# A change to a kernel

A Trainium2 kernel in raw Bass. Each change is traced through the code before it is run; then its result is given, and at the end why.

## The inputs

From the reference program:

~~~python
D_MODEL = 1024
BATCH = 1
SEQ = 256
DEPTH = 2
D_MIX = D_MODEL
MLA_HEADS = 8
NOPE_DIM = 64
ROPE_DIM = 32
V_DIM = 64
QK_DIM = NOPE_DIM + ROPE_DIM
Q_RANK = 256
KV_RANK = 128
MLA_WIDTH = MLA_HEADS * V_DIM
LRU_WIDTH = D_MIX - MLA_WIDTH
LRU_BLOCKS = 8
LRU_BLOCK = LRU_WIDTH // LRU_BLOCKS
CONV_WIDTH = 4
LRU_C = 8.0
IN_SPLITS = (Q_RANK, Q_RANK + KV_RANK, Q_RANK + KV_RANK + ROPE_DIM,
             Q_RANK + KV_RANK + ROPE_DIM + LRU_WIDTH)
IN_COLS = Q_RANK + KV_RANK + ROPE_DIM + 2 * LRU_WIDTH
D_FF = 2816
N_EXPERTS = 8
TOP_K = 2
D_FF_EXPERT = 3584
N_DENSE = (DEPTH + 1) // 2
N_MOE = DEPTH // 2
ROPE_THETA = 10000.0
Q_BLOCK = 128
EPS = 1e-6
kernel_name = "hymba_mla_rglru_moe_adaln_trunk"
~~~

The reference program's inputs, by name, type and shape:

~~~text
x: float32 [1, 256, 1024]
c: float32 [1, 1024]
positions: int32 [1, 256]
w_ada: float32 [2, 2, 1024, 3072]
b_ada: float32 [2, 2, 3072]
norm_gain: float32 [2, 2, 1024]
w_in: float32 [2, 1024, 1440]
latent_gain: float32 [2, 384]
w_q_up: float32 [2, 256, 768]
w_kv_up: float32 [2, 128, 1024]
q_gain: float32 [2, 96]
k_gain: float32 [2, 96]
conv_w: float32 [2, 4, 512]
conv_b: float32 [2, 512]
w_a: float32 [2, 8, 64, 64]
b_a: float32 [2, 512]
w_x: float32 [2, 8, 64, 64]
b_x: float32 [2, 512]
lru_lambda: float32 [2, 512]
out_gain: float32 [2, 1024]
w_out: float32 [2, 1024, 1024]
ffn_w_gate: float32 [1, 1024, 2816]
ffn_w_up: float32 [1, 1024, 2816]
ffn_w_down: float32 [1, 2816, 1024]
router_w: float32 [1, 1024, 8]
moe_w_gate: float32 [1, 8, 1024, 3584]
moe_w_up: float32 [1, 8, 1024, 3584]
moe_w_down: float32 [1, 8, 3584, 1024]
~~~

## The kernel

This version passes the check below. Parts that the changes do not touch are left out, as marked.

~~~python
from contextlib import ExitStack
import numpy as np
import concourse.bass as bass
from concourse import mybir
from concourse.alu_op_type import AluOpType as ALU
F32 = mybir.dt.float32
F32R = mybir.dt.float32r
I32 = mybir.dt.int32
U32 = mybir.dt.uint32
ACT = mybir.ActivationFunctionType
AX = mybir.AxisListType.X
P = 128
# ... lines 13 to 19 left out
SPLITS = 3
# ... lines 21 to 25 left out
def trunk(nc, x_in, c_in, pos_in, w_ada, b_ada, norm_gain, w_in, latent_gain, w_q_up, w_kv_up, q_gain, k_gain,
          conv_w, conv_b, w_a, b_a, w_x, b_x, lru_lambda, out_gain, w_out, ffn_gate, ffn_up, ffn_down,
          router_w, moe_gate, moe_up, moe_down, out):
    _, SEQ, D = x_in.shape
# ... lines 30 to 42 left out
    D_FF = ffn_gate.shape[2]
# ... lines 44 to 46 left out
    NT = SEQ // P
    KD = D // P
    LT = LRU // P
    FW = FT * P
    CHUNKS = D_FF // FW
# ... lines 52 to 57 left out
    with ExitStack() as ctx:
# ... lines 59 to 65 left out
        def sem(name):
            if name not in sems:
                sems[name] = ctx.enter_context(nc.semaphore(name))
            return sems[name]
        ps = ctx.enter_context(nc.psum_tensor("ps", [P, 8, 512], F32))
        PIECE = KD * EW
        HALFP = PIECE // 2
        arena = sb("arena", SLOTS * PIECE)
        CELL = 3 * D
        CELLS = SLOTS * PIECE // CELL
# ... lines 76 to 78 left out
        hT, hTr = (v[:, :].rearrange("p (k n) -> p k n", k=KD) for v in two_views("hT", KD * SEQ))
# ... lines 80 to 88 left out
        colB = sb("colB", 96)
        adav = sb("adav", 4 * 24)[:, :].rearrange("p (a n) -> p a n", a=4)
        adaA = sb("adaA", 4 * KD)[:, :].rearrange("p (a n) -> p a n", a=4)
# ... lines 92 to 103 left out
        wh = splitr[:, 0:SPLITS * HALFP].rearrange("p (s n) -> p s n", s=SPLITS)
        wl = splitr[:, SPLITS * HALFP:].rearrange("p (s n) -> p s n", s=SPLITS)
# ... lines 106 to 114 left out
        xn = part(F, 0, NT, D)
# ... lines 116 to 147 left out
        mT = hT
        ygT = hT
# ... lines 150 to 154 left out
        hh = part(tokensr, 0, KD, SEQ)
        hl = hTr
# ... lines 157 to 161 left out
        hnat = part(F, 0, NT, D)
# ... lines 163 to 168 left out
        yh = part(tokensr, 2 * KD * P, D)
        yl = part(Fr, 2048, D)
        w_tok = rs[:, 32:34]
        w_slot = rs[:, 34:35]
        rowbuf = part(work, 12800, 512)
# ... lines 174 to 176 left out
        ynat = hT[:, 0:KD // 2, :].rearrange("p k n -> p (k n)")
        moe_gate_acc = part(tokens, 2 * D, D)
        moe_gate_bias = tokens[0:1, 0:D]
        gate_row = hT[:, KD // 2:KD, :].rearrange("p k n -> p (k n)")
# ... lines 181 to 186 left out
        SPLIT0, TOKENS = CELLS, CELLS + 2 * SPLITS * HALFP // CELL
        def place(cell, cols):
            if cell < CELLS:
                return arena[:, cell * CELL:cell * CELL + cols]
            if cell < TOKENS:
                return split[:, (cell - SPLIT0) * CELL:(cell - SPLIT0) * CELL + cols]
            return tokens[:, 0:cols]
        units = [("g", 0), ("u", 0)]
        for c in range(1, CHUNKS):
            units += [("g", c), ("u", c), ("d", c - 1)]
# ... lines 197 to 211 stand in the diff
        STEPS += [("gate", 1, k) for k in range(KD)] + [("ada", 2, k) for k in range(KD)]
        STEPS += [("ada", 3, k) for k in range(KD)]
        step = {name: n + 1 for n, name in enumerate(STEPS)}
        late = [("gate", 1, i, None, [("ada_step", step["ada", 1, KD - 1])] if i == 0 else [])
                for i in range(3)]
        late += [("bias", 1, 0, None, [("x_new", NT)])]
        late += [("ada", 2, k, (0, 1, 2, 1, 2, 1, 2, 1)[k],
                  [("ada_step", step["gate", 1, KD - 1] if k == 0 else step["gate", 1, 5] if k < 3 else
                    step["ada", 2, k - 2])]) for k in range(KD)]
        ffn = [("ffn", 0, c, WORK0 + 2 * (c % 3),
                [("f_lo", units.index(("d", c - 3)) + 1)] if c >= 3 else
                ([("o_ps", 2), ("rec", 1)], [], [("wout_done", 5)])[c]) for c in range(CHUNKS)]
        fills += ffn
        last_unit2 = units.index(("d", 8)) + 1
        fills += [
            ("win", 1, 1, 7, [("f_lo", last_unit2)]),
            ("win", 1, 3, 8, []),
            ("win", 1, 2, 2, [("ada_step", step["ada", 2, 6])]),
            ("win", 1, 0, 1, [("ada_step", step["ada", 2, 7])]),
            ("ada", 3, 0, 3, [("f_lo", units.index(("d", 9)) + 1)]),
            ("ada", 3, 1, 4, []),
            ("bias", 2, 0, None, [("f_wused", 3 * CHUNKS)]),
            ("ada", 3, 2, 12, []),
            ("ada", 3, 3, 9, []),
            ("ada", 3, 4, 5, []),
            ("ada", 3, 5, 6, []),
            ("ada", 3, 6, 10, []),
            ("ada", 3, 7, 0, [("grow_ps", 3)]),
            ("small", 1, 0, None, [("wbd_zero", 2)]),
            ("wout", 1, 0, 9, [("ada_step", step["ada", 3, 3])]),
            ("wout", 1, 1, 10, [("ada_step", step["ada", 3, 6])]),
            ("wout", 1, 2, 12, []),
# ... lines 244 to 251 left out
        for i in range(SLOTS):
            fills.append(("moe", 0, i, None, {0: [("rec_ps", 4)], 2: [("rec", 2)], 3: [("rg_ps", 4)], 5: [("wout_done", 13)]}.get(i, [])))
        n_dma = {"ada": 1, "win": 1, "wout": 1, "small": 6}
        landed, total = {}, {}
        for kind, a, i, cell, _ in fills:
# ... lines 257 to 259 left out
        for kind, a, i, cell, _ in late:
            if kind == "ada":
                total["late", cell] = total.get(("late", cell), 0) + 16
                landed[kind, a, i] = (cell, total["late", cell])
        def fill_sem(cell):
            return sem("small_in" if cell is None else f"place{cell}_in")
        def late_sem(cell):
            return sem(f"late{cell}_in")
        def wait_fill(eng, kind, a, i):
            cell, value = landed[kind, a, i]
            eng.wait_ge(late_sem(cell) if (kind, a) == ("ada", 2) else fill_sem(cell), value)
            return cell
        def ada_cols(a):
            return 2 * D if a < 2 else 3 * D
        ffn_gate_bias = place(0, CELL)[0:1, 2 * D:]
        ffn_parts = part(hT.rearrange("p k n -> p (k n)"), 0, NT, 2, 512)
# ... lines 276 to 282 stand in the diff
            k0, n, cell, at = GATE[a][i]
            return (part(place(cell, CELL)[:, at:at + n * D], 0, n, D),
                    w_ada[0, a, k0 * P:(k0 + n) * P, 2 * D:].rearrange("(k p) n -> p k n", p=P))
        def unit(kind, c):
            at = (WORK0 + 2 * (c % 3)) * CELL + "gud".index(kind) * HALFP
            return arena[:, at:at + HALFP]
# ... lines 289 to 310 left out
        def _(sp):
            sp.dma_start(x[:, :, :], x_in[0].rearrange("(t p) d -> p t d", p=P)).then_inc(sem("x_in"), 16)
            def piece(i, e):
# ... lines 314 to 316 left out
                if kind == "d":
                    src = moe_down[0, es, c * EW:(c + 1) * EW, :].rearrange("e (f p) n -> p (e f) n", p=P)
                    dst = part(arena, at, EFT, D)
# ... lines 320 to 324 left out
            for n, (kind, a, i, cell, waits) in enumerate(fills):
# ... lines 326 to 332 left out
                if kind == "ffn":
                    f = slice(i * FW, (i + 1) * FW)
                    for u, src, dims in (("g", ffn_gate[0][:, f].rearrange("(k p) f -> p k f", p=P), (KD, FW)),
                                         ("u", ffn_up[0][:, f].rearrange("(k p) f -> p k f", p=P), (KD, FW)),
                                         ("d", ffn_down[0][f, :].rearrange("(f p) n -> p f n", p=P), (FT, D))):
                        sp.dma_start(part(unit(u, i), 0, *dims), src).then_inc(sem(f"ffn_{u}{i % 3}_in"), 16)
                    continue
                s = fill_sem(cell)
                if kind == "ada":
                    w = ada_cols(a)
                    sp.dma_start(place(cell, w), w_ada[a // 2, a % 2, i * P:(i + 1) * P, 0:w]).then_inc(s, 16)
# ... lines 344 to 358 left out
                else:
                    sp.dma_start(wq, w_q_up[a].rearrange("(k p) n -> p k n", p=P)).then_inc(s, 16)
                    sp.dma_start(wkv, w_kv_up[a]).then_inc(s, 16)
                    for g, w in enumerate((w_a, w_x)):
                        pair = w[a].rearrange("(i two) r c -> two r i c", two=2)
                        for two in range(2):
                            r = slice(64 * two, 64 * two + 64)
# ... lines 366 to 386 left out
        def _(pool):
# ... lines 388 to 395 left out
            for i, f in enumerate(inv_freq):
# ... lines 397 to 404 left out
            g.iota(iota[:, :], pattern=[[1, SEQ + 1]], base=0, channel_multiplier=0,
                   allow_small_or_imprecise_dtypes=True).then_inc(sem("consts"), 1)
# ... lines 407 to 413 stand in the diff
                    pool.wait_ge(sem("setup"), 2)
                g.memset(wbd[:, 0, :, :], 0.0).then_inc(sem("g2"), 1)
# ... lines 416 to 420 left out
                if l == 0:
                    for kind, a, k, cell, waits in late:
                        for name, value in waits:
                            pool.wait_ge(sem(name), value)
                        if kind == "gate":
# ... lines 426 to 428 left out
                        if kind == "bias":
                            g.dma_start(ffn_gate_bias, b_ada[0, 1, 2 * D:].unsqueeze(0))\
                                .then_inc(sem("late_bias_in"), 16)
                            continue
                        g.dma_start(place(cell, 3 * D), w_ada[a // 2, a % 2, k * P:(k + 1) * P, :])\
                            .then_inc(late_sem(cell), 16)
            pool.wait_ge(sem("ada_red"), 4)
            g.dma_start(moe_gate_bias, b_ada[1, 1, 2 * D:].unsqueeze(0)).then_inc(sem("late_bias_in"), 16)
# ... lines 437 to 442 left out
        def _(pe):
            mm = nc.tensor.matmul
            tr = nc.tensor.transpose
            def ada_rows(k):
                w = place(wait_fill(pe, "ada", 0, k), 2 * D)
# ... lines 448 to 450 left out
                last.then_inc(sem("ada_row"), 1)
# ... lines 452 to 455 left out
            def ada_columns(acc, js, bank, last_step):
                pe.wait_ge(sem("ada_step"), last_step)
                for j in js:
                    last = mm(ps[:, bank, j:j + 96], acc[:, j * P:(j + 1) * P], ones[:, 0:96],
                              start=True, stop=True)
# ... lines 461 to 483 stand in the diff
                    last = tr(ps[:, tile_bank(n, t) + j // 4, (j % 4) * P:(j % 4 + 1) * P], xn[:, t, j * P:(j + 1) * P],
                              ident[:, :])
                last.then_inc(sem("xT_ps"), 1)
            def tile_ready(n, t):
                pe.wait_ge(sem("hT_act"), tile_count(n, t))
                pe.wait_ge(sem("hT_dve"), tile_count(n, t))
            def mixer(l):
                if l == 0:
                    pe.wait_ge(sem("cpad"), 2)
# ... lines 493 to 504 stand in the diff
                    gate_row_sums(place(0, CELL)[:, 2 * D:], 6)
                    tile_transposes(2, 1)
# ... lines 507 to 509 left out
                def win(k, a, b):
                    return parts[k // 2][:, k % 2, a:b]
                def latents(t, k):
                    return mm(ps[:, 4 + t, 0:LAT], hT[:, k, t * P:(t + 1) * P], win(k, 0, LAT),
                              start=(k == 0), stop=(k == KD - 1), skip_group_check=True)
                def recurrent(which, k):
                    b0 = (6, 0)[which]
                    for i in range(LT):
                        c0 = LAT + which * LRU + i * P
                        last = mm(ps[:, b0 + i // 2, (i % 2) * SEQ:(i % 2 + 1) * SEQ], win(k, c0, c0 + P),
                                  hT[:, k, :], start=(k == 0 and i % 2 == 0), stop=(k == KD - 1),
                                  skip_group_check=True)
                    return last
                for i in range(4):
                    parts.append(part(place(wait_fill(pe, "win", l, i), 2 * IN_COLS), 0, 2, IN_COLS))
# ... lines 525 to 534 left out
                    if i == 3:
                        last.then_inc(sem("rec_ps"), 1)
# ... lines 537 to 539 left out
                        for c in range(3):
                            for t in range(NT):
                                last = tr(ps[:, 2 + c // 2, (c % 2) * SEQ + t * P:(c % 2) * SEQ + (t + 1) * P],
# ... lines 543 to 546 left out
                    if l == 0 and i == 2:
                        pe.wait_ge(sem("ada_step"), step["gate", 0, KD - 1])
                        gate_row_sums(gacc, 2)
                last.then_inc(sem("rec_ps"), 1)
                pe.wait_ge(sem("cT"), l + 1)
                wait_fill(pe, "small", l, 0)
                for t, (bq, bk) in enumerate(((4, 2), (6, 0))):
# ... lines 554 to 610 left out
                for h in range(H):
                    last = tr(ps[:, 4 + h // 4, (h % 4) * P:(h % 4 + 1) * P], s0[:, h, :], ident[:, :])
                last.then_inc(sem("pT_ps"), 1)
                for half, b0 in ((0, 6), (1, 0)):
                    pe.wait_ge(sem("p"), 3 * l + 2 + half)
                    for kt in range(NT):
                        for h in range(4 * half, 4 * half + 4):
                            last = tr(ps[:, b0 + kt, (h % 4) * P:(h % 4 + 1) * P], s1[:, h, kt * P:(kt + 1) * P],
# ... lines 619 to 624 left out
                last.then_inc(sem("o_ps"), 1)
# ... lines 626 to 630 left out
                        for kt in range(NT):
                            last = mm(ps[:, 7, h * V:(h + 1) * V], PT[:, 1 + kt, h, :], v_sb[:, kt, h * V:(h + 1) * V],
                                      start=(kt == 0), stop=(kt == NT - 1))
# ... lines 634 to 641 stand in the diff
                        last = tr(ps[:, i // 2, (i % 2) * SEQ + t * P:(i % 2) * SEQ + (t + 1) * P],
# ... lines 643 to 651 stand in the diff
                        last = mm(ps[:, bank, :], mT[:, k, t * P:(t + 1) * P],
                                  parts[k // 3][:, k % 3, half * 512:(half + 1) * 512], start=(k == k0),
                                  stop=(k == k0 + LT - 1))
                    last.then_inc(sem("wout_done"), 1)
                pe.wait_ge(sem("mT_a"), 2 * l + 1)
# ... lines 657 to 664 stand in the diff
                    for i in range(LT):
                        last = mm(ps[:, 3, t:t + 1], la[:, i, t * P:(t + 1) * P], ones[:, 0:1],
                                  start=(i == 0), stop=(i == LT - 1))
                last.then_inc(sem("rss_ps"), 1)
                pe.wait_ge(sem("mT_a"), 2 * l + 2)
                for t in range(NT):
                    for half in range(2):
                        if t == 1 and half == 1:
# ... lines 673 to 679 stand in the diff
                    mm(out_, h, xl, start=False, stop=False, skip_group_check=True)
                    return mm(out_, lo, xh, start=False, stop=last_, skip_group_check=True)
                def down_triple(out_, xh, xl, at, first, last_):
                    b, c0 = at
                    h, lo = wh[:, b, c0:c0 + 512], wl[:, b, c0:c0 + 512]
# ... lines 685 to 687 left out
                for n, (kind, c) in enumerate(units):
                    if n == len(units) - 1:
# ... lines 690 to 692 left out
                        ada_reduce(place(0, 3 * D), 2 * KD, 0, step["ada", 2, KD - 1])
                    pe.wait_ge(sem("f_lo"), n + 1)
                    if kind == "d":
                        pe.wait_ge(sem("fl"), c + 1)
                        for t in range(NT):
                            for half in range(2):
                                for f in range(FT):
                                    fs = slice(f * SEQ + t * P, f * SEQ + (t + 1) * P)
                                    last = down_triple(ps[:, 4 + 2 * t + half, :], fh[:, c % 2, fs], fl[:, c % 2, fs],
                                                       (n % SPLITS, f * D + half * 512), c == 0 and f == 0,
                                                       c == CHUNKS - 1 and f == FT - 1)
                                if c == CHUNKS - 1 and (t, half) != (NT - 1, 1):
# ... lines 705 to 707 left out
                    if kind == "g" and c >= 2:
                        pe.wait_ge(sem("f_hid"), c - 1)
# ... lines 710 to 716 stand in the diff
            def experts():
                def logits(t):
                    for k in range(KD):
                        last = mm(ps[:, 2 + t, 0:NE], hT[:, k, t * P:(t + 1) * P], rw[:, k, :],
                                  start=(k == 0), stop=(k == KD - 1))
                    last.then_inc(sem("lg_ps"), 1)
                tile_transposes(3, 0)
# ... lines 724 to 727 left out
                tile_transposes(3, 1)
# ... lines 729 to 733 left out
                for t in range(NT):
                    for j in range(KD):
                        last = tr(ps[:, 4 + 2 * t + j // 4, (j % 4) * P:(j % 4 + 1) * P], hT[:, j, t * P:(t + 1) * P],
# ... lines 737 to 838 left out
            tr(ps[:, 0, P:P + 96], rowsB[0:96, :], ident[0:96, 0:96]).then_inc(sem("cols_ps"), 1)
# ... lines 840 to 847 left out
        def _(act):
# ... lines 849 to 859 left out
            for i, v in enumerate((q_gain, k_gain)):
# ... lines 861 to 863 left out
            for l in range(DEPTH):
                for i, v in enumerate((q_gain, k_gain)):
# ... lines 866 to 869 left out
            A(cact[:, :], colA[:, C0:C0 + KD], ACT.Tanh, scale=0.5).then_inc(sem("a_set"), 1)
            A(m2ls[:, :], colA[:, LM:LM + 8], ACT.Abs).then_inc(sem("a_set"), 1)
            act.wait_ge(sem("a_set"), 2)
            A(m2ls[:, :], m2ls[:, :], ACT.Exp, scale=-1.0).then_inc(sem("a_set"), 1)
# ... lines 874 to 876 left out
            A(identr[:, :], ident[:, :], ACT.Copy).then_inc(sem("a_set"), 1)
            A(maskr, mask, ACT.Copy).then_inc(sem("a_set"), 1)
# ... lines 879 to 883 left out
            def evacuate_tile(n, t):
                act.wait_ge(sem("xT_ps"), tile_count(n, t))
                act.wait_ge(sem("mod"), n + 1)
                for j in range(KD // 2):
# ... lines 888 to 916 stand in the diff
                for t in range(NT):
                    act.wait_ge(sem("cn"), 2 * l + t + 1)
                    for i, (a, b) in enumerate(((0, Q_RANK), (Q_RANK, RAW), (RAW, LAT))):
                        last = A(sq[:, t, a:b], cn[:, t, a:b], ACT.Square, scale=float((b - a) ** -0.5),
# ... lines 921 to 924 left out
                act.wait_ge(sem("rec_ps"), 2 * l + 1)
                A(xp[:, :, TAPS - 1:], bank2(6).rearrange("p (i n) -> p i n", i=LT), ACT.Copy).then_inc(sem("xp"), 1)
                act.wait_ge(sem("xp"), l + 1)
                for i in range(LT):
                    last = A(lx[:, i, :], xp[:, i, 0:SEQ], ACT.Identity, bias=colA[:, CB + 4 * l + i:CB + 4 * l + i + 1],
                             scale=colA[:, CW + 16 * l + i:CW + 16 * l + i + 1])
                last.then_inc(sem("tap0"), 1)
                act.wait_ge(sem("rec_ps"), 2 * l + 2)
                A(gr, bank2(0).rearrange("p (i n) -> p i n", i=LT), ACT.Copy).then_inc(sem("rec_sb"), 1)
                act.wait_ge(sem("rec_sb"), l + 1)
                A(lq, gr, ACT.Square).then_inc(sem("g_sq"), 1)
                def squares(t):
# ... lines 937 to 946 left out
                    A(v_sb[:, t, :].rearrange("p (h n) -> p h n", h=H), kv[:, :, NOPE:NOPE + V], ACT.Copy,
                      scale=rs[:, 33 + 3 * t:34 + 3 * t]).then_inc(sem("v"), 1)
                def turned_q(t, bq):
                    act.wait_ge(sem("qkT_ps"), 4 * l + 2 * t + 1)
                    A(qT[0:QK, :, t * P:(t + 1) * P], ps[0:QK, bq:bq + 2, :].rearrange("p b (h n) -> p (b h) n", h=4),
                      ACT.Copy, scale=gainc[0:QK, 4 + l:5 + l]).then_inc(sem("qT"), 1)
# ... lines 953 to 957 left out
                A(kT[0:QK, :, 0:P], ps[0:QK, 2:4, :].rearrange("p b (h n) -> p (b h) n", h=4), ACT.Copy)\
# ... lines 959 to 961 left out
                def gate_tanh(g, dst):
                    act.wait_ge(sem("rg_ps"), 2 * l + g + 1)
                    for i in range(LT):
                        last = A(dst[:, i, :], ps[:, 2 + i // 2, (i % 2) * SEQ:(i % 2 + 1) * SEQ], ACT.Tanh,
                                 bias=hb[:, g * 8 + l * LT + i:g * 8 + l * LT + i + 1], scale=0.5)
                    last.then_inc(sem("rg"), 1)
                def exps(n, buf, b0, keys, at, heads):
                    act.wait_ge(sem("nmax"), 3 * l + n + 1)
                    per = 512 // keys
                    for h in heads:
                        src = ps[:, b0 + (h - heads[0]) // per, (h % per) * keys:(h % per + 1) * keys]
                        last = A(buf[:, h, :], src, ACT.Exp, bias=mx[:, at + h:at + h + 1], scale=SCALE,
# ... lines 974 to 980 left out
                A(PT[:, 1, 4:8, :].rearrange("p h n -> p (h n)"), ps[:, 0, :], ACT.Copy).then_inc(sem("pT_a"), 1)
                act.wait_ge(sem("rg"), 2 * l + 1)
                for i in range(LT):
                    m = slice(l * LT + i, l * LT + i + 1)
                    last = A(lr[:, i, :], la[:, i, :], ACT.Exp, bias=nm2[:, m], scale=nm2[:, m])
                last.then_inc(sem("lt"), 1)
                for i in range(LT):
                    m = slice(l * LT + i, l * LT + i + 1)
                    last = A(la[:, i, :], la[:, i, :], ACT.Tanh, bias=m2ls[:, m], scale=m2ls[:, m])
                last.then_inc(sem("lt"), 1)
                act.wait_ge(sem("g_arg"), l + 1)
                A(lq, lq, ACT.Tanh, scale=GELU_B).then_inc(sem("g_tanh"), 1)
                act.wait_ge(sem("onT_ps"), l + 1)
                for i in range(2):
                    last = A(mT[:, i, :], ps[:, 0, i * SEQ:(i + 1) * SEQ], ACT.Copy,
                             scale=colA[:, OG + 8 * l + i:OG + 8 * l + i + 1])
# ... lines 997 to 1001 left out
                for t in range(NT):
                    A(part(work, (11776, 12288)[t], H * V), osb[:, t, :, :].rearrange("p h n -> p (h n)"), ACT.Square,
                      accum_out=st[:, t:t + 1]).then_inc(sem("ss_o"), 1)
                root(NT)
                act.wait_ge(sem("rec"), l + 1)
                for i in range(LT):
                    last = A(mT[:, LT + i, :], lx[:, i, :], ACT.Copy,
                             scale=colA[:, OG + 8 * l + LT + i:OG + 8 * l + LT + i + 1])
# ... lines 1010 to 1016 stand in the diff
            def dense():
                def high(n):
                    kind, c = units[n]
                    act.wait_ge(sem(f"ffn_{kind}{c % 3}_in"), 16 * (c // 3 + 1))
# ... lines 1021 to 1031 stand in the diff
                    if kind == "u":
                        act.wait_ge(sem("f_wused"), n + 1)
                        A(f_tg, ps[:, 2 * (c % 2), :], ACT.Tanh, scale=0.5).then_inc(sem("f_tanh"), 1)
                        act.wait_ge(sem("f_hid"), c + 1)
                        A(fh[:, c % 2, :], f_hid, ACT.Copy).then_inc(sem("fh"), 1)
                    if n + SPLITS < len(units):
                        high(n + SPLITS)
                act.wait_ge(sem("grow_ps"), 2)
                A(gacc, bank2(2), ACT.Copy).then_inc(sem("ffn_gate"), 1)
            def experts():
                norm(3)
                high(0, 1)
                for t in range(NT):
                    act.wait_ge(sem("hnat_ps"), t + 1)
                    A(hnat[:, t, :], bank2(4 + 2 * t), ACT.Copy).then_inc(sem("hnat"), 1)
                act.wait_ge(sem("grow_ps"), 4)
                A(gate_row, bank2(0), ACT.Copy).then_inc(sem("gate_row"), 1)
                act.wait_ge(sem("w_dif"), 1)
                A(st[:, 8:10], st[:, 8:10], ACT.Tanh, scale=0.5).then_inc(sem("w_exp"), 1)
                high_h(0)
                high(0, 2)
# ... lines 1053 to 1056 left out
            def high(p, j):
                i = j // 2
                n = NP // SLOTS * p + i // SLOTS + 1
                act.wait_ge(sem(f"piece{piece_slot(i)}_in"), 16 * n)
                act.wait_ge(sem("w_used"), p * HP + j + 1)
                A(wh[:, j % SPLITS, :], piece_half(j), ACT.Copy).then_inc(sem("w_hi"), 1)
            def high_h(p):
                for half in range(2):
                    act.wait_ge(sem("gath_ps"), 2 * p + half + 1)
                    A(hTh[:, half * 4:half * 4 + 4, :].rearrange("p k n -> p (k n)"), ps[:, 2 + half, :], ACT.Copy)\
                        .then_inc(sem("hT_hi"), 1)
            def one_pass(p):
                for j in range(HP):
                    if j == 0:
                        act.wait_ge(sem("y_sb"), p + 1)
                        A(yh, ynat, ACT.Copy).then_inc(sem("yh"), 1)
                    if j == 3:
                        act.wait_ge(sem("spread_ps"), 2 * p + 2)
                        act.wait_ge(sem("swT_ps"), p + 1)
                        A(swTr, ps[:, 7, 0:NT * P], ACT.Copy)
                        A(w_slot, ps[:, 7, NT * P:NT * P + 1], ACT.Copy).then_inc(sem("swT"), 1)
                    if j in silu_after:
                        c = silu_after[j]
                        act.wait_ge(sem("w_used"), p * HP + j + 1 + SPLITS)
                        A(e_tg, ps[:, 2 * (c % 2), :], ACT.Tanh, scale=0.5).then_inc(sem("e_tanh"), 1)
# ... lines 1082 to 1095 left out
        def _(dve):
            v = nc.vector
            chain = [0]
            def link(ins):
                chain[0] += 1
                ins.then_inc(sem("dve"), 1)
                dve.wait_ge(sem("dve"), chain[0])
            roots = [0]
            def steps(kind, a, ks):
                for k in ks:
                    n = step[kind, a, k]
                    if kind == "ada":
                        w = place(wait_fill(dve, "ada", a, k), ada_cols(a))
                        acc = place((0, TOKENS, 0, TOKENS)[a], ada_cols(a))
                    else:
                        if a == 0:
                            dve.wait_ge(sem("gate_in"), 16 * len(GATE[0]))
                        else:
                            dve.wait_ge(sem("late_gate_in"), 16 * len(GATE[1]))
                        k0, _, cell, at = [g for g in GATE[a] if g[0] <= k][-1]
                        w = place(cell, CELL)[:, at + (k - k0) * D:at + (k - k0 + 1) * D]
                        acc = gacc
                    if k == 0:
                        ins = v.tensor_scalar(acc, w, cact[:, 0:1], None, ALU.mult)
                    else:
                        ins = v.scalar_tensor_tensor(out=acc, in0=w, scalar=cact[:, k:k + 1], in1=acc, op0=ALU.mult,
                                                     op1=ALU.add)
                    ins.then_inc(sem("ada_step"), 1)
                    dve.wait_ge(sem("ada_step"), n)
# ... lines 1125 to 1130 left out
            def normalise(n, t):
                dve.wait_ge(sem("ss_n"), 2 * n + t + 1)
                rstd(1, 1.0 / D, t)
                if n == 0:
                    dve.wait_ge(sem("x_in"), 16)
                v.tensor_scalar(xn[:, t, :], x[:, t, :], rs[:, t:t + 1], None, ALU.mult).then_inc(sem("xn"), 1)
# ... lines 1137 to 1140 left out
            v.tensor_copy(colB[:, :], ps[:, 0, P:P + 96]).then_inc(sem("cols_in"), 1)
# ... lines 1142 to 1194 left out
            def modulation(a):
                dve.wait_ge(sem("ada_red"), (1, 2, 3, 4)[a])
                n = 2 * KD
                if a == 0:
                    link(v.tensor_tensor(adav[:, 0, 0:16].rearrange("p (r i) -> p r i", r=4),
# ... lines 1200 to 1206 stand in the diff
            def gate_broadcast(a, bank):
# ... lines 1208 to 1227 stand in the diff
                dve.wait_ge(sem("mod"), n + 1)
                for j in range(KD // 2, KD):
                    last = v.tensor_scalar(hT[:, j, t * P:(t + 1) * P],
                                           ps[:, tile_bank(n, t) + 1, (j - 4) * P:(j - 3) * P],
                                           adaA[:, n, j:j + 1], adav[:, n, j:j + 1], ALU.mult, ALU.add)
                last.then_inc(sem("hT_dve"), 1)
            def down_update(t, half):
# ... lines 1235 to 1238 left out
                cols = slice(512 * half, 512 * half + 512)
# ... lines 1240 to 1256 left out
            def rope(dst, src, tables, shape, tmp):
# ... lines 1258 to 1260 left out
                v.tensor_tensor(dst[:, :, 0:HALF], tmp[0][:, :, 0:HALF], tmp[0][:, :, HALF:ROPE], ALU.subtract)
                link(v.tensor_tensor(dst[:, :, HALF:ROPE], tmp[1][:, :, 0:HALF], tmp[1][:, :, HALF:ROPE], ALU.add))
            def mixer(l):
                norm(2 * l)
                if l == 0:
                    dve.wait_ge(sem("gains_in"), 64)
# ... lines 1267 to 1274 stand in the diff
                for t in range(NT):
                    dve.wait_ge(sem("lat_ps"), 2 * l + t + 1)
                    v.tensor_copy(cn[:, t, :], ps[:, 4 + t, 0:LAT]).then_inc(sem("cn"), 1)
# ... lines 1278 to 1339 left out
                def row_max(n, b0, nb, keys, at):
                    dve.wait_ge(sem("s_ps"), 3 * l + n + 1)
                    m = mx[:, at:at + nb * 512 // keys]
                    link(v.tensor_reduce(m, bank2(b0, nb).rearrange("p (h n) -> p h n", n=keys), AX, ALU.max))
# ... lines 1344 to 1365 left out
                def heads_out(t):
                    dve.wait_ge(sem("o_ps"), 2 * l + t + 1)
# ... lines 1368 to 1375 left out
                dve.wait_ge(sem("onT_ps"), l + 1)
                for c in range(2, LT):
# ... lines 1378 to 1385 stand in the diff
                link(v.scalar_tensor_tensor(out=lr, in0=lq2, scalar=-2.0, in1=lr, op0=ALU.add, op1=ALU.mult))
                dve.wait_ge(sem("rg"), 2 * l + 2)
# ... lines 1388 to 1395 left out
                v.scalar_tensor_tensor(out=lx, in0=lq, scalar=-0.5, in1=gr, op0=ALU.mult, op1=ALU.mult)\
                    .then_inc(sem("rec"), 1)
                def update(t, half, n, scale):
                    bank = (4 + 2 * t + half, 2 * t + half)[n]
                    cols = slice(512 * half, 512 * half + 512)
                    dve.wait_ge(sem("wout_done"), 8 * l + 4 * n + 2 * t + half + 1)
                    link(v.scalar_tensor_tensor(out=yx[:, half, :], in0=ps[:, bank, :], scalar=scale,
# ... lines 1403 to 1405 left out
                        ins.then_inc(sem("x_new"), 1)
                    else:
# ... lines 1408 to 1420 stand in the diff
                        .then_inc(sem("gate_ok"), 1)
# ... lines 1422 to 1451 stand in the diff
                    if kind == "u":
                        dve.wait_ge(sem("f_tanh"), c + 1)
# ... lines 1454 to 1459 left out
                        v.tensor_tensor(fl[:, c % 2, :], f_hid, fh[:, c % 2, :].bitcast(F32), ALU.subtract)\
                            .then_inc(sem("fl"), 1)
                    if n + SPLITS < len(units):
                        low(n + SPLITS)
                    if kind == "u" and c < 2:
                        steps("gate", 1, range(3 * c, 3 * c + 3))
                    if kind == "u" and c == 2:
                        steps("gate", 1, (6,))
# ... lines 1468 to 1470 left out
                        steps("gate", 1, (7,))
                    if kind == "d" and 1 <= c < 1 + KD:
                        steps("ada", 2, (c - 1,))
                modulation(2)
# ... lines 1475 to 1481 left out
            def experts():
                evacuate_tile(3, 1)
# ... lines 1484 to 1551 left out
            def low(p, j):
                dve.wait_ge(sem("w_hi"), p * HP + j + 1)
                v.tensor_tensor(wl[:, j % SPLITS, :], piece_half(j), wh[:, j % SPLITS, :].bitcast(F32),
                                ALU.subtract).then_inc(sem("w_lo"), 1)
            def low_h(p):
                for half in range(2):
                    dve.wait_ge(sem("hT_hi"), 2 * p + half + 1)
                    v.tensor_tensor(hTl[:, half * 4:half * 4 + 4, :].rearrange("p k n -> p (k n)"),
                                    ps[:, 2 + half, :],
                                    hTh[:, half * 4:half * 4 + 4, :].rearrange("p k n -> p (k n)").bitcast(F32),
                                    ALU.subtract).then_inc(sem("hT_lo"), 1)
# ... lines 1563 to 1572 left out
            def one_pass(p):
                for j in range(HP):
                    if j == 0:
                        dve.wait_ge(sem("yh"), p + 1)
                        v.tensor_tensor(yl, ynat, yh.bitcast(F32), ALU.subtract).then_inc(sem("yl"), 1)
# ... lines 1578 to 1591 left out
                    if j in turn_after:
                        c = turn_after[j]
                        dve.wait_ge(sem("fT_hi"), p * ECHUNKS + c + 1)
                        high, low_ = fT_parts(c)
# ... lines 1596 to 1628 left out
~~~

## The check

Each version is built for the chip and then run in the instruction-level simulator with its race detector on. The run must end, and the outputs must be finite and agree with the reference within bounds. A version can fail by a data race, a semaphore race, a deadlock, NaN or inf, wrong values, a read of memory that it has not written, or a refusal by the build. The simulator fills memory that was never written with NaN and refuses most reads of bytes that still belong to an earlier tile.

## Change 1, to the kernel above

~~~diff
--- before.py
+++ after.py
@@ -197,15 +197,19 @@
         units.append(("d", CHUNKS - 1))
         SS0 = (0, 1, 2, TOKENS, 5, 6, 7, 8)
         fills = [("ada", 0, k, c, []) for k, c in enumerate(SS0)]
-        fills += [("win", 0, i, SPLIT0 + i, []) for i in range(4)]
-        fills += [("gate", 0, i, None, [("ada_row", 6)] if i == 3 else []) for i in range(5)]
+        fills += [("win", 0, 0, SPLIT0, [])]
+        fills += [("gate", 0, i, None, []) for i in range(3)]
+        fills += [("win", 0, 1, SPLIT0 + 1, [])]
+        fills += [("gate", 0, i, None, [("ada_row", 6)] if i == 3 else []) for i in (3, 4)]
+        fills += [("win", 0, 2, SPLIT0 + 2, [])]
+        fills += [("ada", 1, k, c, []) for k, c in enumerate((TOKENS, 0, 1))]
+        fills += [("win", 0, 3, SPLIT0 + 3, [])]
         fills += [("bias", 0, 0, None, [])]
+        fills += [("ada", 1, 3, 2, []), ("ada", 1, 4, 8, [("ada_row", 8)])]
         fills += [("small", 0, 0, None, [("wbd_zero", 1)])]
-        fills += [("ada", 1, k, c, w) for k, (c, w) in enumerate((
-            (TOKENS, []), (0, []), (1, []), (2, []), (12, [("rec_ps", 2)])))]
-        fills += [("wout", 0, i, SPLIT0 + i, []) for i in range(3)]
-        fills += [("ada", 1, k, c, w) for k, c, w in (
-            (5, 0, [("ada_step", 8 + 2)]), (6, 1, [("ada_step", 8 + 3)]), (7, 2, [("ada_step", 8 + 4)]))]
+        fills += [("ada", 1, 5, 5, [("ada_step", 6)]), ("ada", 1, 6, 6, [("ada_step", 8)]),
+                  ("ada", 1, 7, 0, [("ada_step", 8 + 2)])]
+        fills += [("wout", 0, i, SPLIT0 + (0, 1, 3)[i], [("rec_ps", 2)] if i == 0 else []) for i in range(3)]
         GATE = (((0, 1, 1, 2 * D), (1, 1, 2, 2 * D), (2, 1, TOKENS, 2 * D), (3, 3, 5, 0), (6, 2, 6, 0)),
                 ((0, 3, 1, 0), (3, 3, 2, 0), (6, 2, 0, 0)))
         STEPS = [("gate", 0, k) for k in range(KD)] + [("ada", 1, k) for k in range(KD)]
@@ -276,7 +280,7 @@
         def tile_bank(n, t):
             return (0 if n == 2 else 4) + 2 * t
         def tile_count(n, t):
-            return (3 if n == 2 else 5) + t
+            return 2 * n + t
         def gate_home(a):
             return place(0, CELL)[:, 2 * D:] if a == 0 else place(11, CELL)[:, 2 * D:]
         def gate_piece(a, i):
@@ -407,7 +411,7 @@
             for l in range(DEPTH):
                 if l:
                     pool.wait_ge(sem("ada_step"), step["ada", 3, 1])
-                    pool.wait_ge(sem("xT_ps"), 4)
+                    pool.wait_ge(sem("xT_ps"), tile_count(2, 1))
                 else:
                     pool.wait_ge(sem("cols_in"), 1)
                     pool.wait_ge(sem("xT_ps"), 1)
@@ -461,23 +465,17 @@
                 return last
             def ada_reduce(acc, n, bank, last_step):
                 ada_columns(acc, range(n), bank, last_step).then_inc(sem("ada_red"), 1)
-            def norm_transposes(n, meanwhile=None):
-                b0 = 4 * (n % 2)
-                for t in range(NT):
-                    pe.wait_ge(sem("xn"), 2 * n + t + 1)
+            def norm_transposes():
+                for t in range(NT):
+                    pe.wait_ge(sem("xn"), t + 1)
                     for j in range(KD):
-                        last = tr(ps[:, b0 + j // 2, (j % 2) * SEQ + t * P:(j % 2) * SEQ + (t + 1) * P],
+                        last = tr(ps[:, j // 2, (j % 2) * SEQ + t * P:(j % 2) * SEQ + (t + 1) * P],
                                   xn[:, t, j * P:(j + 1) * P], ident[:, :])
-                    if t == 0 and meanwhile:
-                        meanwhile()
                 last.then_inc(sem("xT_ps"), 1)
             def gate_row_sums(acc, bank):
                 for half in range(2):
                     last = mm(ps[:, bank + half, :], ones[:, :], acc[:, 512 * half:512 * half + 512], start=True, stop=True)
                 last.then_inc(sem("grow_ps"), 1)
-            def h_ready(n):
-                pe.wait_ge(sem("hT_act"), n + 1)
-                pe.wait_ge(sem("hT_dve"), n + 1)
             def tile_transposes(n, t):
                 pe.wait_ge(sem("xn"), 2 * n + t + 1)
                 for j in range(KD):
@@ -493,12 +491,13 @@
                     for k in range(4):
                         ada_rows(k)
                 if l == 0:
-                    norm_transposes(0)
+                    norm_transposes()
                     for k in range(4, KD):
                         ada_rows(k)
                     pe.wait_ge(sem("row_sb"), 1)
                     row_columns(rowbuf, 6).then_inc(sem("ada_red"), 1)
-                    h_ready(0)
+                    pe.wait_ge(sem("hT_act"), 1)
+                    pe.wait_ge(sem("hT_dve"), 1)
                 else:
                     tile_transposes(2, 0)
                     pe.wait_ge(sem("x_new"), 2 * NT)
@@ -634,8 +633,7 @@
                 last.then_inc(sem("o_ps"), 1)
                 pe.wait_ge(sem("rg"), 2 * l + 1)
                 gates(1, range(LT // 2))
-                if l == 1:
-                    ada_columns(place(TOKENS, 3 * D), range(KD), 5, step["ada", 3, KD - 1])
+                ada_columns(place(TOKENS, 3 * D), range(KD), 5, step["ada", 2 * l + 1, KD - 1])
                 pe.wait_ge(sem("o_sb"), 2 * l + 2)
                 for i in range(LT):
                     for t in range(NT):
@@ -643,9 +641,8 @@
                                   osb[:, t, 2 * i:2 * i + 2, :].rearrange("p a b -> p (a b)"), ident[:, :])
                 last.then_inc(sem("onT_ps"), 1)
                 gates(1, range(LT // 2, LT))
-                if l == 1:
-                    ada_columns(place(TOKENS, 3 * D), range(KD, 2 * KD), 5, step["ada", 3, KD - 1])\
-                        .then_inc(sem("ada_red"), 1)
+                ada_columns(place(TOKENS, 3 * D), range(KD, 2 * KD), 5, step["ada", 2 * l + 1, KD - 1])\
+                    .then_inc(sem("ada_red"), 1)
                 parts = [part(place(wait_fill(pe, "wout", l, i), 3 * D), 0, 3, D) for i in range(3)]
                 def project(t, half, k0, bank):
                     for k in range(k0, k0 + LT):
@@ -657,8 +654,8 @@
                 pe.wait_ge(sem("mT_d"), l + 1)
                 for t in range(NT):
                     for half in range(2):
-                        if l == 1 and t == 0 and half == 1:
-                            pe.wait_ge(sem("mod"), 4)
+                        if t == 0 and half == 1:
+                            pe.wait_ge(sem("mod"), 2 * l + 2)
                         project(t, half, 0, 4 + 2 * t + half)
                 pe.wait_ge(sem("recsq"), l + 1)
                 for t in range(NT):
@@ -673,7 +670,8 @@
                             pe.wait_ge(sem("ms"), rec_ms[l])
                         project(t, half, LT, 2 * t + half)
             def dense():
-                norm_transposes(1, lambda: ada_reduce(place(TOKENS, 3 * D), 2 * KD, 0, step["ada", 1, KD - 1]))
+                tile_transposes(1, 0)
+                tile_transposes(1, 1)
                 def triple(out_, w, xh, xl, first, last_):
                     h, lo = (s[:, w[0], w[1]:w[1] + P] for s in (wh, wl))
                     mm(out_, h, xh, start=first, stop=False, skip_group_check=True)
@@ -710,7 +708,7 @@
                     for f in range(FT):
                         for k in range(KD):
                             if n == 0 and f == 0 and k % 4 == 0:
-                                pe.wait_ge(sem("hl"), k // 4 + 1)
+                                pe.wait_ge(sem("hl"), NT + k // 4 + 1)
                             last = triple(ps[:, 2 * (c % 2) + (kind == "u"), f * SEQ:(f + 1) * SEQ],
                                           (n % SPLITS, k * FW + f * P), hh[:, k, :], hl[:, k, :], k == 0, k == KD - 1)
                     last.then_inc(sem("f_wused"), 1)
@@ -888,29 +886,27 @@
                     last = A(hT[:, j, t * P:(t + 1) * P], ps[:, tile_bank(n, t), j * P:(j + 1) * P], ACT.Identity,
                              bias=adav[:, n, j:j + 1], scale=adaA[:, n, j:j + 1])
                 last.then_inc(sem("hT_act"), 1)
-            def norm(n, meanwhile=None):
-                if n == 0:
-                    act.wait_ge(sem("x_in"), 16)
+            def sum_squares(n):
                 for t in range(NT):
                     if n:
                         act.wait_ge(sem("x_new"), 2 * (n - 1) + t + 1)
                     A(xn[:, t, :], x[:, t, :], ACT.Square, accum_out=st[:, t:t + 1]).then_inc(sem("ss_n"), 1)
                     root(1, t)
+            def norm(n):
                 if n == 0:
-                    act.wait_ge(sem("ada_row"), KD)
-                    A(rowbuf, ps[:, 7, :], ACT.Copy).then_inc(sem("row_sb"), 1)
-                if n >= 2:
+                    act.wait_ge(sem("x_in"), 16)
+                sum_squares(n)
+                if n:
                     for t in range(NT):
                         evacuate_tile(n, t)
                     return
-                if meanwhile:
-                    meanwhile()
-                act.wait_ge(sem("xT_ps"), n + 1)
-                act.wait_ge(sem("mod"), n + 1)
-                b0 = 4 * (n % 2)
+                act.wait_ge(sem("ada_row"), KD)
+                A(rowbuf, ps[:, 7, :], ACT.Copy).then_inc(sem("row_sb"), 1)
+                act.wait_ge(sem("xT_ps"), 1)
+                act.wait_ge(sem("mod"), 1)
                 for j in range(KD // 2):
-                    last = A(hT[:, j, :], ps[:, b0 + j // 2, (j % 2) * SEQ:(j % 2 + 1) * SEQ], ACT.Identity,
-                             bias=adav[:, n, j:j + 1], scale=adaA[:, n, j:j + 1])
+                    last = A(hT[:, j, :], ps[:, j // 2, (j % 2) * SEQ:(j % 2 + 1) * SEQ], ACT.Identity,
+                             bias=adav[:, 0, j:j + 1], scale=adaA[:, 0, j:j + 1])
                 last.then_inc(sem("hT_act"), 1)
             def mixer(l):
                 norm(2 * l)
@@ -1010,7 +1006,11 @@
                 last.then_inc(sem("mT_a"), 1)
                 A(la, lx, ACT.Square).then_inc(sem("recsq"), 1)
                 root(NT, 4)
-                if l == 1:
+                if l == 0:
+                    act.wait_ge(sem("ffn_g0_in"), 16)
+                    act.wait_ge(sem("wout_done"), 4)
+                    A(wh[:, 0, :], unit("g", 0), ACT.Copy).then_inc(sem("f_hi"), 1)
+                else:
                     act.wait_ge(sem("piece0_in"), 16)
                     act.wait_ge(sem("wout_done"), 12)
                     A(wh[:, 0, :], piece_half(0), ACT.Copy).then_inc(sem("w_hi"), 1)
@@ -1021,11 +1021,13 @@
                     if n >= SPLITS:
                         act.wait_ge(sem("f_wused"), n - SPLITS + 1)
                     A(wh[:, n % SPLITS, :], unit(kind, c), ACT.Copy).then_inc(sem("f_hi"), 1)
-                norm(1, lambda: high(0))
-                for half, ready in enumerate(("hT_act", "hT_dve")):
-                    act.wait_ge(sem(ready), 2)
-                    A(hh[:, 4 * half:4 * half + 4, :], hT[:, 4 * half:4 * half + 4, :], ACT.Copy)\
-                        .then_inc(sem("hh"), 1)
+                sum_squares(1)
+                for t in range(NT):
+                    evacuate_tile(1, t)
+                    for half, ready in enumerate(("hT_act", "hT_dve")):
+                        act.wait_ge(sem(ready), tile_count(1, t))
+                        A(hh[:, 4 * half:4 * half + 4, t * P:(t + 1) * P], hT[:, 4 * half:4 * half + 4, t * P:(t + 1) * P],
+                          ACT.Copy).then_inc(sem("hh"), 1)
                 high(1)
                 high(2)
                 for n, (kind, c) in enumerate(units):
@@ -1200,7 +1202,7 @@
                                          ps[:, 6, 0:32].rearrange("p (i r) -> p r i", i=4)[:, 0:4, :],
                                          colB[:, 0:16].rearrange("p (r i) -> p r i", r=4), ALU.add))
                 else:
-                    link(v.tensor_tensor(adav[:, a, 0:n], ps[:, (0, 0, 0, 5)[a], 0:n], colB[:, 24 * a:24 * a + n], ALU.add))
+                    link(v.tensor_tensor(adav[:, a, 0:n], ps[:, (0, 5, 0, 5)[a], 0:n], colB[:, 24 * a:24 * a + n], ALU.add))
                 v.scalar_tensor_tensor(out=adaA[:, a, :], in0=adav[:, a, 8:16], scalar=1.0,
                                        in1=colA[:, NG + 8 * a:NG + 8 * a + 8], op0=ALU.add, op1=ALU.mult)\
                     .then_inc(sem("mod"), 1)
@@ -1208,20 +1210,17 @@
                 dve.wait_ge(sem("grow_ps"), a + 1)
                 dve.wait_ge(sem("bias_in"), 16 * (a // 2 + 1))
                 v.tensor_tensor(gate_home(a), bank2(bank), gate_home(a), ALU.add).then_inc(sem("gate_ok"), 1)
-            def norm(n, meanwhile=None):
-                if n == 2:
+            def norm(n):
+                if n:
                     for t in range(NT):
-                        evacuate_tile(2, t)
+                        evacuate_tile(n, t)
                     return
-                modulation(n)
-                if meanwhile:
-                    meanwhile()
-                dve.wait_ge(sem("xT_ps"), n + 1)
-                dve.wait_ge(sem("mod"), n + 1)
-                b0 = 4 * (n % 2)
+                modulation(0)
+                dve.wait_ge(sem("xT_ps"), 1)
+                dve.wait_ge(sem("mod"), 1)
                 for j in range(KD // 2, KD):
-                    last = v.tensor_scalar(hT[:, j, :], ps[:, b0 + j // 2, (j % 2) * SEQ:(j % 2 + 1) * SEQ],
-                                           adaA[:, n, j:j + 1], adav[:, n, j:j + 1], ALU.mult, ALU.add)
+                    last = v.tensor_scalar(hT[:, j, :], ps[:, j // 2, (j % 2) * SEQ:(j % 2 + 1) * SEQ],
+                                           adaA[:, 0, j:j + 1], adav[:, 0, j:j + 1], ALU.mult, ALU.add)
                 last.then_inc(sem("hT_dve"), 1)
             def evacuate_tile(n, t):
                 dve.wait_ge(sem("xT_ps"), tile_count(n, t))
@@ -1267,8 +1266,9 @@
                 rope_tables(l)
                 if l == 0:
                     steps("gate", 0, range(KD))
-                    steps("ada", 1, range(3))
+                    steps("ada", 1, range(6))
                     gate_broadcast(0, 2)
+                    steps("ada", 1, (6, 7))
                 else:
                     gate_broadcast(2, 6)
                     steps("ada", 3, range(KD))
@@ -1378,8 +1378,7 @@
                     last = v.tensor_scalar(mT[:, c, :], ps[:, 1, (c - 2) * SEQ:(c - 1) * SEQ],
                                            colA[:, OG + 8 * l + c:OG + 8 * l + c + 1], None, ALU.mult)
                 last.then_inc(sem("mT_d"), 1)
-                if l == 1:
-                    modulation(3)
+                modulation(2 * l + 1)
                 dve.wait_ge(sem("g_tanh"), l + 1)
                 v.scalar_tensor_tensor(out=gr, in0=lq, scalar=1.0, in1=gr, op0=ALU.add, op1=ALU.mult)\
                     .then_inc(sem("lq_free"), 1)
@@ -1408,13 +1407,9 @@
                         link(ins)
                 dve.wait_ge(sem("ss_o"), 2 * l + 2)
                 rstd(NT, 1.0 / (H * V))
-                if l == 0:
-                    steps("ada", 1, (3, 4))
                 for t in range(NT):
                     for half in range(2):
                         update(t, half, 0, rs[:, t:t + 1])
-                    if l == 0:
-                        steps("ada", 1, (5 + t,))
                 if l == 1:
                     dve.wait_ge(sem("late_bias_in"), 32)
                     v.tensor_tensor(moe_gate_acc[0:1, :], moe_gate_acc[0:1, :], moe_gate_bias, ALU.add)\
@@ -1422,30 +1417,34 @@
                 dve.wait_ge(sem("rss_ps"), l + 1)
                 rstd(NT, 1.0 / LRU, 4, ps[:, 3, 0:NT])
                 assert rec_ms[l] == roots[0]
-                if l == 0:
-                    steps("ada", 1, (7,))
                 update(0, 0, 1, rs[:, 4:5])
                 if l == 1:
                     low(0, 0)
+                else:
+                    dve.wait_ge(sem("f_hi"), 1)
+                    v.tensor_tensor(wl[:, 0, :], unit("g", 0), wh[:, 0, :].bitcast(F32), ALU.subtract)\
+                        .then_inc(sem("f_lo"), 1)
                 update(0, 1, 1, rs[:, 4:5])
                 update(1, 0, 1, rs[:, 5:6])
                 normalise(2 * l + 1, 0)
                 update(1, 1, 1, rs[:, 5:6])
-                if l == 1:
-                    evacuate_tile(3, 0)
+                evacuate_tile(2 * l + 1, 0)
                 normalise(2 * l + 1, 1)
             def dense():
                 def low(n):
                     dve.wait_ge(sem("f_hi"), n + 1)
                     v.tensor_tensor(wl[:, n % SPLITS, :], unit(*units[n]), wh[:, n % SPLITS, :].bitcast(F32),
                                     ALU.subtract).then_inc(sem("f_lo"), 1)
-                norm(1, lambda: low(0))
-                dve.wait_ge(sem("hT_dve"), 2)
-                for half in range(2):
-                    hs = slice(4 * half, 4 * half + 4)
-                    dve.wait_ge(sem("hh"), half + 1)
-                    v.tensor_tensor(hl[:, hs, :], hT[:, hs, :], hh[:, hs, :].bitcast(F32), ALU.subtract)\
-                        .then_inc(sem("hl"), 1)
+                def low_tokens(t):
+                    ts = slice(t * P, (t + 1) * P)
+                    for half in range(2):
+                        hs = slice(4 * half, 4 * half + 4)
+                        dve.wait_ge(sem("hh"), 2 * t + half + 1)
+                        v.tensor_tensor(hl[:, hs, ts], hT[:, hs, ts], hh[:, hs, ts].bitcast(F32), ALU.subtract)\
+                            .then_inc(sem("hl"), 1)
+                low_tokens(0)
+                evacuate_tile(1, 1)
+                low_tokens(1)
                 low(1)
                 low(2)
                 for n, (kind, c) in enumerate(units):
~~~

### Trace

1. Hunks in order.
 - `fills`: `win`, `gate`, `ada` 1 and `wout` reordered; `ada` 1 k=3..7 move to cells 2, 8, 5, 6, 0; `wout` goes to SPLIT0+0, 1, 3.
 - `tile_count` becomes `2 * n + t`; Pool's `xT_ps` wait follows it.
 - PE: `norm_transposes` serves n=0 only; `ada_columns` into bank 5 in both layers; `mod` wait `2 * l + 2`; dense uses `tile_transposes(1, t)`; `hl` wait gains NT.
 - ACT: `sum_squares` split out; first `wh[:, 0, :]` copy moved into the layer 0 mixer; `hh` made per tile.
 - DVE: `modulation(1)` reads bank 5 in the mixer; `ada` 1 steps all early; first `low` and `evacuate_tile(1, 0)` placed as in layer 1; `low_tokens` added in `dense`.

2. Geometry. A `unit` is HALFP wide and holds KD*FW; `f * SEQ` with a 512-column bank gives FT=2, FW=256, HALFP=2048, 11 chunks. PIECE is 4096 and CELL 3072. The split area is 12288 columns, four cells. The waits on `("d", 8)` for cells 7 and 8 and `("d", 9)` for cell 3 fit WORK0=3, and `gate_home(1)` in cell 11 fits CELLS=12, SPLIT0=12, TOKENS=16. `wh[0]` then lies in cell 12 and `wl[0]` (column 6144 of split) in cell 14.

3. Does each new fill overwrite data still needed?
 - Gate pieces 0..2 use columns 2D.. of cells 1, 2, 16, while `ada` 0 uses 0..2D: disjoint.
 - Gate 3 into cell 5 waits `ada_row` 6, so k=0..5 are consumed. `ada` 1 k=0..2 into 16, 0, 1 and k=3 into 2 follow on the same queue after that wait.
 - k=4 into cell 8 waits `ada_row` 8; cell 8 held `ada` 0 k=7.
 - k=5 into cell 5 waits `ada_step` 6, after gate steps 3..5. k=6 into cell 6 waits 8, after gate steps 6 and 7. k=7 into cell 0 waits 10, after `ada` 1 k=1, which sat there.
 Every reuse has its wait.

4. Are the landing counts unambiguous? Cell 0 goes 16, 32, 48, and the 48 is issued only after the reader of 32 has finished. Cells 5 and 6 reach 32; gates count on `gate_in`, whose DVE wait is for all five. Where several in flight share a count, as the gates do, the wait is for the total.

5. Might mixer scratch live in cells 5, 6 or 8 and be written while `ada` 1 is still there? The definitions of the work buffers are left out. In ACT's printed order, the mixer's buffer writes follow `act.wait_ge(sem("cn"), 2 * l + t + 1)`. DVE increments `cn` after `steps("ada", 1, (6, 7))`, and each step waits for itself. So ACT scratch writes follow all reads of those cells. `rowbuf`, written earlier, is at work offset 12800; if work begins at cell 3 that is cell 7, which receives none of these fills. Layer 1 loads `ada` 3 into 3..6 under the same DVE order, and `win` into 7, 8, which PE reads.

6. FFN chunk 1 fills cells 5 and 6 with an empty wait list. Chunk 0, ahead of it on SP, waits `rec` 1, a DVE increment later than every `ada` 1 step. Chunk 2, over cells 7 and 8, also waits `wout_done` 5. Closed.

7. Pool's late gate fills wait `ada_step` 16, now reached earlier. They write cells 1, 2 and 0[0:2D]. All steps through 16 have read those cells, and `gate_home(0)` is cell 0[2D:], untouched. The bias over it still waits `x_new` NT.

8. Can the early split copies destroy `wout`? Parts: part 0 holds k=0..2 in cell 12, part 1 k=3..5 in 13, part 2 k=6, 7 in 15. The attention half uses k=0..3, the recurrent half 4..7. ACT waits `wout_done` 4 before writing `wh[0]` at columns 0..2047 of cell 12, so part 0 is finished. DVE writes `wl[0]` into cell 14 after `f_hi` 1; that cell last held `win` 2, dead at `rec_ps` 2. Moving part 2 to cell 15 keeps it clear. `high(1)` comes after the xT transposes, which follow all projects on PE; the Trainium skill says MATMULs complete in program order.

9. Deadlock at the new ACT wait? `ffn_g0_in` needs `rec` 1 and `o_ps` 2, both earlier than it; `wout_done` 4 needs `mT_a`, `mT_d` and `mod` 2. DVE issues `modulation(1)` after `mT_d` and before `g_tanh`, and waits `ada_red` 2, which PE posts after `onT_ps` and its second gates. PE's gates are not behind `mod`. The DVE wait on `f_hi` 1 comes after `update(0, 0, 1)`; ACT has by then passed `root(NT, 4)`. For the early steps, k=5..7 stand behind `small` on SP, whose `wbd_zero` 1 depends on `cols_in`, `xT_ps` 1 and `setup`, none of which needs a later DVE step. `win` 3 is ahead of the `ada_row` 8 wait. No cycle.

10. Counters. `xT_ps`: 1 for n=0, then 2, 3 for n=1, 4, 5 for n=2, 6, 7 for n=3; `2 * n + t` gives just these. `hT_act` and `hT_dve` advance likewise. `ada_red` is 1, 2, 3, 4, matching `(1, 2, 3, 4)[a]`. `mod` is 2 in layer 0, matching `2 * l + 2`. `f_hi` and `f_lo` each receive unit 0 once, in the mixer, and dense resumes with 1 and 2. `hl` ends at 4; PE waits 3 for k=0 and 4 for k=4, so both tiles of each half are in.

11. PSUM banks. Bank 5 takes the ada columns; `mod` is awaited before the project at t=0, half=1, which is bank 5. The Trainium skill makes access by two engines at once to the same bank and quadrant an error, so tiles matter: n=1 uses banks 4, 5 then 6, 7. The attention updates that read 4..7 precede `normalise(1, 0)`, whose `xn` 3 gates the transposes. ACT reads bank 4 and DVE bank 5; t=1 likewise 6 and 7. Dense g and u start in banks 0 and 1 only after `hl`, which follows DVE's last update.

12. Aliases. `mT` is `hT`: DVE's `evacuate_tile(1, 0)` follows the `wout_done` 8 wait, and ACT's follows `xT_ps` 2, behind the projects. `hh` covers tokens[0:2048], the accumulator: ACT waits `mod` 2, after PE read it. `hl` overwrites `hT` per tile after the matching `hh` increment: t=0 gives 1, 2, t=1 gives 3, 4. Each half's producer was awaited by ACT with `tile_count(1, t)`. The in-place subtract reads and writes the same elements.

13. Forecast. No fault is found. The riskiest access is the early `wh[0]`/`wl[0]` pair over live `wout` cells; `act.wait_ge(sem("wout_done"), 4)` and the move to SPLIT0+3 close it. The residual risk is in unprinted scratch layouts and bank 5 users in layer 0, which share layer 1's order. The version is expected to pass.

Verdict before the run: it passes the check (chance of passing: 86 in 100).

### Result

The version failed with a data race.

~~~text
RaceCondition: Single-core race (core 0)
WRITE(arena) without proper synchronization with prior op WRITE(arena) which is Activation instruction #96, but this WRITE is only synchronized with Activation instructions through #95. The current op is SDMA packets on HWDGE queue of SP (qSPDynamicHW) engines 0,1,2,3,4,5,6,7,8,9,10,11,12,13,14,15 (#41 on engine 0).
Prior Instruction I-3624 : ACT Activation out=[dt.float32@arena_set+20992:[[28672, 128], [1, 512]], dt.float32@st_set:[[48, 128], [1, 1]]] in=[dt.float32@F_set+1792:[[3724, 128], [1, 512]], 0, 1, 0] func=ActivationFunctionType.Square  update:S[ss_o]++1
Current Instruction I-103 :  SP DMACopy out=[dt.float32@arena_set+19456:[[28672, 128], [1024, 2], [1, 1024]]] in=[dt.float32@in_ffn_w_down_set+262144:[[1024, 128], [131072, 2], [1, 1024]]] queue=qSPDynamicHW mode=Copy oob_is_err=True cce_op=AluOpType.bypass single_packet=False ant_dge_precooked=True  update:S[ffn_d1_in]+=16
~~~

## Trying a fix

The current DMA (I-103) writes FFN chunk 1's down part at arena columns 19456 to 21503, which is cell 5 at 15360 plus two HALFP. The prior write (I-3624) is ACT's `ss_o` Square for t=0 at 20992, 512 columns: 9216 plus work offset 11776. Chunk 1 has an empty wait list. Chunk 0's `rec` 1 comes from DVE before `dve.wait_ge(sem("ss_o"), 2)`, so it orders nothing after ACT #95. Before the change, `ada` 1 k=7 waited for `ada_step` 12, a step issued behind that DVE wait, and stood ahead of the FFN on SP. The new wait, `("ada_step", 8 + 2)`, belongs to an early step and lost that edge. SP can itself wait for the squares; chunk 1 is the first fill over them, and a wait there leaves chunk 0 and the early steps alone. The t=1 square starts at 21504, in chunk 2, which `wout_done` 5 already orders through `mT_a` 2.

~~~diff
--- before.py
+++ after.py
@@ -225,5 +225,5 @@
         ffn = [("ffn", 0, c, WORK0 + 2 * (c % 3),
                 [("f_lo", units.index(("d", c - 3)) + 1)] if c >= 3 else
-                ([("o_ps", 2), ("rec", 1)], [], [("wout_done", 5)])[c]) for c in range(CHUNKS)]
+                ([("o_ps", 2), ("rec", 1)], [("ss_o", 2)], [("wout_done", 5)])[c]) for c in range(CHUNKS)]
         fills += ffn
         last_unit2 = units.index(("d", 8)) + 1
~~~

Both layer 0 squares finish before chunk 1 is issued, as DVE's own wait for count 2 guaranteed earlier. Layer 1's increments follow these on ACT, so the count is unambiguous. ACT reaches the squares before it waits for `ffn_g0_in`, and chunk 0 is already issued, so no cycle is added. What remains is a later race in the early split copies or the per-tile `hh` and `hl`, which the failed run may not have reached. Chance of passing: 84 in 100.

The patched version passed the check.

The run confirms that the squares now precede chunk 1's DMA and that the rest of the change holds; the patched version was not run on a chip. It cures the fault. Count 1 would cover the t=0 square, which alone lies in chunk 1; count 2 also holds the fill for the t=1 square. Given up is the overlap of chunk 1's g and u loads with both squares, and of its d load with the t=1 square; the overlap of the d load with the t=0 square was the fault itself. No other printed place needs the wait.

## Why change 1 failed

The deciding rule is that a cross-engine overwrite needs a semaphore chain from the earlier write. It rests on the message and on the Trainium skill's big-picture page, where engines are independent processors that meet only through semaphores. Before the change these lines were protected indirectly, by a wait written for an `ada` tenant of cell 2. A chip could be harmed: a Square landing after the DMA would corrupt down-projection weights (not run).

The trace in hindsight. Step 6 went wrong. It took "FFN chunk 1 fills cells 5 and 6 with an empty wait list" and closed it because `rec` 1 is "later than every `ada` 1 step". Only the `ada` tenants were checked, and not the mixer's scratch in the same cells. Step 5 considered that scratch only against the `ada` fills. The printed `(11776, 12288)[t]`, with the work start that step 5 itself supposed, puts the t=0 output inside cell 6, and the printed ACT order puts the Square before `act.wait_ge(sem("rec"), l + 1)`, with nothing from it to `rec`. No step listed what the deleted `("ada_step", 8 + 4)` had carried.

Step 2 also misplaced the split area. The message's row of 28672 gives 9 arena cells, so SPLIT0 is 9 and TOKENS 13; `wout` 1 at cells 9, 10 and 12 already hinted at it. `place(11, CELL)` lies in the split area. Step 8's cells 12, 13, 15 and 14 are 9, 10, 12 and 11, and step 3's cell 16 is 13; the conclusions that rest on those numbers survive. Step 1 also lists `ada` 1 k=3 as moved to cell 2, where the old `fills` already put it; only its place in the queue changed.

To carry over. When a change moves steps earlier or drops a semaphore wait from a DMA queue, list every event the old wait implied through the incrementing engine's program order, and recheck each later fill on that queue against the scratch reads and writes, by column, that only that chain ordered.
